# A change to a kernel

A Trainium2 kernel in raw Bass. Each change is traced through the code before it is run; then its result is given, and at the end why.

## The inputs

From the reference program:

~~~python
D_MODEL = 1024
BATCH = 1
SEQ = 512
DEPTH = 2
N_EVEN = (DEPTH + 1) // 2
N_ODD = DEPTH // 2
D_FF = 2816
RMS_EPS = 1e-6
ROPE_THETA = 10000.0
GLA_HEADS = 4
GLA_DK = 64
GLA_DV = 128
GLA_GATE_RANK = 16
GLA_GATE_TAU = 16.0
GLA_CHUNK = 64
POOL_WINDOWS = (2, 4, 8, 16)
POOL_GROUPS = 4
POOL_GROUP_DIM = 128
POOL_DIM = POOL_GROUPS * POOL_GROUP_DIM
ATT_HEADS = 8
ATT_KV_HEADS = 2
ATT_HEAD_DIM = 128
IDX_HEADS = 4
IDX_DIM = 64
TOPK_MAX = 256
Q_BLOCK = 128
EVEN_SIZES = (GLA_HEADS * GLA_DK, GLA_HEADS * GLA_DK, GLA_HEADS * GLA_DV, GLA_HEADS * GLA_DV, GLA_GATE_RANK, POOL_DIM)
EVEN_IN = sum(EVEN_SIZES)
EVEN_SPLITS = tuple(int(s) for s in np.cumsum(EVEN_SIZES)[:-1])
EVEN_MIX = GLA_HEADS * GLA_DV + POOL_DIM
ODD_SIZES = (ATT_HEADS * ATT_HEAD_DIM, ATT_KV_HEADS * ATT_HEAD_DIM, ATT_KV_HEADS * ATT_HEAD_DIM, IDX_HEADS * IDX_DIM, IDX_DIM, IDX_HEADS)
ODD_IN = sum(ODD_SIZES)
ODD_SPLITS = tuple(int(s) for s in np.cumsum(ODD_SIZES)[:-1])
CHUNK = 64
def setup_inputs(seed=0):
    out = dict(first_inputs(seed))
    for name, value in second_inputs(seed + 1).items():
        if name != "x":
            out[name + "_2"] = value
    return out
def setup_inputs(seed=0):
    import zlib
    import numpy as np
    out = dict(_drawn_inputs(seed))
    spreads = {}
    factors = {'ffn1_norm': 3.213,
     'ffn2_norm': 4.175,
     'gla_out_norm': 14.901,
     'pool_scale': 10.645,
     'final_norm': 2.782,
     'ada_b_2': 3.18,
     'a_norm_w_2': 3.113,
     'b_qn_w_2': 8.0,
     'b_kn_w_2': 8.0}
    for name, (base, spread) in spreads.items():
        noise = np.random.default_rng([zlib.crc32(name.encode()), seed]).standard_normal(out[name].shape)
        drawn = base * np.exp(spread * noise) if base else spread * noise
        out[name] = __import__('jax').numpy.asarray(drawn.astype(out[name].dtype))
    for name, factor in factors.items():
        out[name] = (out[name] * factor).astype(out[name].dtype)
    return out
~~~

## The kernel

This version passes the check below. Parts that the changes do not touch are left out, as marked.

~~~python
from contextlib import ExitStack
import concourse.bass as bass
from concourse import mybir
ALU = mybir.AluOpType
ACT = mybir.ActivationFunctionType
AX = mybir.AxisListType
F32 = mybir.dt.float32
F32R = mybir.dt.float32r
I32 = mybir.dt.int32
P = 128
T = 512
D = 1024
KT = D // P
TT = T // P
FF = 2816
FT = FF // P
# ... lines 17 to 31 left out
FOX_HEADS, FOX_DH = 16, 64
INV_BLOCK = 16
INV_PART = 64
# ... lines 35 to 40 stand in the diff
GDN_B_ALL, GDN_T_ALL = 1 + (6 + 2) * GDN_QK, 1 + (6 + KT) * GDN_QK
FOX_P = 1 + 4 * (FOX_HEADS // 2)
ADA_P = 2 * 3 * KT
ADA_FFNS, ADA_TURNS = (2, 3), 6
STAGES = [("ffn0", FFN_B, FFN_T), ("gla", GLA_P + KT, GLA_P + KT), ("ffn1", FFN_B, FFN_T), ("ffn2", FFN_B, FFN_T),
          ("dsa", DSA_P + KT, DSA_P + KT), ("ffn3", FFN_B, FFN_T),
          ("gdn", GDN_B_ALL, GDN_T_ALL), ("fox", FOX_P + KT, FOX_P + KT)]
BASE, _b, _t = {}, 0, 0
for _n, _nb, _nt in STAGES:
    BASE[_n] = (_b, _t)
# ... lines 51 to 55 left out
        first = BASE[f"ffn{f}"][0] + AHEAD
        n += max(0, min(b - first, 4 * ADA_TURNS))
    return n
def raw_of(b):
    return b + ada_loads_before(b)
R_FFN1, R_MIX, R_FFN2, R_FINAL, R_NORM2, R_FINAL2 = 0, 16, 32, 48, 56, 72
R_GLAN, R_POOLS, R_GATEB, R_GDNN, R_C, R_QN, R_KN, R_INV128, R_INV64 = 80, 84, 88, 90, 91, 99, 100, 101, 102
R_CONV, R_ADAB = P, 2 * P
class Steps:
    def __init__(self, sem, names, lead=0):
        self.sem, self.names, self.n, self.lead = sem, list(names), len(names), lead
        self.at = {name: k + 1 + lead for k, name in enumerate(self.names)}
# ... lines 68 to 73 left out
    def after(self, name, turn=0):
        return self.sem, turn * self.n + self.at[name]
    def turns_before(self, turn):
        return self.sem, turn * self.n + self.lead
def col(i, n=1, step=T):
    return bass.ds(i * step, n * step)
def first_and_second_block(nc, a, out):
    with ExitStack() as ctx:
        def sem(name):
            return ctx.enter_context(nc.semaphore(name))
# ... lines 84 to 88 left out
        hres = sb("hres", KT * T)
        x_hi, x_lo = sb("x_hi", KT * T, F32R), sb("x_lo", KT * T, F32R)
        w_raw = [sb(f"w_raw{s}", D) for s in range(RAW)]
        w_hi = [sb(f"w_hi{s}", D, F32R) for s in range(SPLIT)]
        w_lo = [sb(f"w_lo{s}", D, F32R) for s in range(SPLIT)]
        sumsq, rstd = sb("sumsq", T), sb("rstd", T)
        arena = cursor[0]
        cursor[0] += 48 * T * 4
        def tile(name, k, n=1, dt=F32):
            assert k + n <= 48
            return nc.alloc_sbuf_tensor_at(name, [P, n * T], dt, offset=arena + k * T * 4)
        h_hi, h_lo = tile("h_hi", 0, FT, F32R), tile("h_lo", FT, FT, F32R)
        gate_s = [tile(f"gate_s{s}", 44 + s) for s in range(2)]
        prod = [tile(f"prod{s}", 46 + s) for s in range(2)]
# ... lines 103 to 127 left out
        cond = sb("cond", KT)
        mod = sb("mod", ADA_P)
        gain2 = sb("gain2", 3 * KT)
# ... lines 131 to 136 stand in the diff
        w_loaded = [sem(f"w_loaded{s}") for s in range(RAW)]
        part_loaded = sem("part_loaded")
        w_hi_done = sem("w_hi_done")
        w_lo_done = sem("w_lo_done")
        block_done = sem("block_done")
        tile_free = sem("tile_free")
# ... lines 143 to 152 left out
        weighted_done, shift_log, total_log = sem("weighted_done"), sem("shift_log"), sem("total_log")
        xn_done, x_hi_done, x_ready = sem("xn_done"), sem("x_hi_done"), sem("x_ready")
# ... lines 155 to 160 stand in the diff
        out_normed, out_turned, out_stored = (sem(n) for n in ("out_normed", "out_turned", "out_stored"))
        out_taken = [sem(f"out_taken{h}") for h in range(2)]
        block = ctx.enter_context(nc.Block())
        pe_, act_, dve_, pool_, sp_ = nc.tensor, nc.scalar, nc.vector, nc.gpsimd, nc.sync
        def load_raw(sp, raw, src, i=0, n=0, cols=(0, P), kts=KT):
            sp.wait_ge(w_lo_done, raw + 1 + i * n)
            dst = w_raw[raw % RAW].rearrange("p (k c) -> p k c", c=P)[:, 0:kts, cols[0]:cols[1]]
            sp.dma_start(dst, src).then_inc(w_loaded[raw % RAW], 16)
        def load(sp, b, src, i=0, n=0, cols=(0, P), kts=KT):
            load_raw(sp, raw_of(b), src, i, n, cols, kts)
        def load_parts(sp, b, before, parts):
            raw = raw_of(b)
            sp.wait_ge(w_lo_done, raw + 1)
            for k, (src, (c0, c1)) in enumerate(parts):
                dst = w_raw[raw % RAW].rearrange("p (k c) -> p k c", c=P)[:, :, c0:c1]
                if k < len(parts) - 1:
                    sp.dma_start(dst, src).then_inc(part_loaded, 16)
                    sp.wait_ge(part_loaded, 16 * (before + k + 1))
                else:
                    sp.dma_start(dst, src).then_inc(w_loaded[raw % RAW], 16)
        def loaded(raw, i=0, n=0):
            return w_loaded[raw % RAW], 16 * (raw // RAW + 1) + i * (16 * n // RAW)
        def split_hi(act, b, i=0, n=0, raws=None):
            raw = raw_of(b)
            act.wait_ge(*loaded(raw, i, n if raws is None else raws))
            act.wait_ge(block_done, b + 1 + i * n)
            act.activation(w_hi[b % SPLIT][:], w_raw[raw % RAW][:], ACT.Copy).then_inc(w_hi_done, 1)
        def split_lo(dve, b, i=0, n=0):
            dve.wait_ge(w_hi_done, b + 1 + i * n)
            s = b % SPLIT
            dve.tensor_tensor(w_lo[s][:], w_raw[raw_of(b) % RAW][:], w_hi[s][:].bitcast(F32), ALU.subtract).then_inc(w_lo_done, 1)
        def products(pe, b, out, rhs_hi, rhs_lo, kts, first, last, i=0, n=0, part=None, parts=2, raws=None, low=None):
            if not part:
                pe.wait_ge(w_lo_done, RAW + raw_of(b) + 1 + i * (n if raws is None else raws))
            s = b % SPLIT
            for kk, kt in enumerate(kts):
# ... lines 197 to 199 left out
                for m, (lhs, rhs) in enumerate(((w_hi[s], rhs_hi), (w_hi[s], rhs_lo), (w_lo[s], rhs_hi))):
                    if low is not None and m == 1:
                        pe.wait_ge(x_ready, low)
                    mm = pe.matmul(out, lhs[:, w], rhs(kt), start=first and kk == 0 and m == 0,
                                   stop=last and kk == len(kts) - 1 and m == 2)
            if part is None or part == parts - 1:
                mm.then_inc(block_done, 1)
        def x_of(buf):
            return lambda kt: buf[:, kt * T:kt * T + T]
        def weight_cols(w, i, k0=0, k1=KT):
            return w.rearrange("(k p) n -> p k n", p=P)[:, k0:k1, i]
# ... lines 211 to 224 left out
        def project_pe(pe, run, b0, t0, count, r=None, begun=0):
            def one(u, i, n, part=None):
                if not part:
                    pe.wait_ge(tile_free, t0 + u + 1 + i * n)
                products(pe, b0 + u, bank[(t0 + u) % BANKS][:], x_of(x_hi), x_of(x_lo), range(KT), True, True, i, n, part)
            if not begun:
                first_product(pe, run, b0, t0)
                begun = 1
# ... lines 233 to 250 left out
        def first_product(pe, run, b0, t0, count=1):
            for k in range(KT):
                pe.wait_ge(x_hi_done, KT * run + k + 1)
                for u in range(count):
                    if k == 0:
                        pe.wait_ge(tile_free, t0 + u + 1)
                    products(pe, b0 + u, bank[(t0 + u) % BANKS][:], x_of(x_hi), x_of(x_lo), range(KT), True, True, part=k, parts=KT,
                             low=None if u else KT * run + k + 1)
        def project_dve(dve, b0, t0, count, take):
            def one(u, i, n):
                split_lo(dve, b0 + u + AHEAD, i, n)
                dve.wait_ge(block_done, SPLIT + b0 + u + 1 + i * n)
                take(u + i * n, bank[(t0 + u) % BANKS][:]).then_inc(tile_free, 1)
# ... lines 264 to 273 left out
        def down_act(act, b0, kts, after, begun=0):
# ... lines 275 to 291 left out
        def down_dve(dve, b0, t0, kts, scale, after=None, begun=0):
# ... lines 293 to 407 left out
        def fold_hi(act, gain, k, ready, count0):
            act.wait_ge(ready, count0 + k)
            x = slice(k * T, k * T + T)
            act.activation(x_hi[:, x], hres[:, x], ACT.Copy, scale=gain[:, k:k + 1]).then_inc(x_hi_done, 1)
# ... lines 412 to 416 left out
        def fold_dve(dve, gain, run, ready, count0):
            def after(k):
                dve.wait_ge(ready, count0 + k)
                dve.wait_ge(x_hi_done, KT * run + k + 1)
                x = slice(k * T, k * T + T)
                dve.scalar_tensor_tensor(x_lo[:, x], hres[:, x], gain[:, k:k + 1], x_hi[:, x].bitcast(F32),
                                         ALU.mult, ALU.subtract).then_inc(x_ready, 1)
# ... lines 424 to 427 left out
        def folded_act(act, r):
# ... lines 429 to 432 left out
            act.activation(rstd[:], bank[4][:], ACT.Copy).then_inc(rstd_done, 1)
# ... lines 434 to 437 left out
        def norm_act(act, r, run, shift):
# ... lines 439 to 444 left out
            for k in range(KT):
                act.wait_ge(xn_done, KT * (run - FOLDED) + k + 1)
                act.activation(x_hi[:, k * T:k * T + T], xn[k % 2][:], ACT.Identity, bias=shift[:, k:k + 1]).then_inc(x_hi_done, 1)
# ... lines 448 to 450 left out
        def norm_dve(dve, r, run, gain, shift):
            dve.wait_ge(rstd_in_bank, roots_in_bank(r))
            def low(k):
                dve.wait_ge(x_hi_done, KT * run + k + 1)
                hi = x_hi[:, k * T:k * T + T].bitcast(F32)
                dve.scalar_tensor_tensor(x_lo[:, k * T:k * T + T], xn[k % 2][:], shift[:, k:k + 1], hi,
                                         ALU.add, ALU.subtract).then_inc(x_ready, 1)
            for k in range(KT):
                if k >= 2:
                    low(k - 2)
                    dve.wait_ge(x_ready, KT * run + k - 1)
# ... lines 462 to 471 left out
        def ada_of(f):
            return f in ADA_FFNS
        def ffn_sp(sp, f, wi, wo, behind=None):
            b0, _ = BASE[f"ffn{f}"]
            def own(o, i=0, n=0, raws=0):
                src = weight_cols(wi, bass.ds(i * (n // 2 * P) + o // 2 * P + o % 2 * FF, P))
                load_raw(sp, raw_of(b0 + o), src, i, raws)
            for o in range(AHEAD):
                own(o)
                if behind:
                    behind(o)
            turns = ADA_TURNS if ada_of(f) else 0
            if turns:
                m = ADA_FFNS.index(f)
                with sp.Fori(0, turns) as i:
                    for u in range(4):
# ... lines 488 to 493 stand in the diff
            for o in range(o0 + (2 * FT - o0) // 4 * 4, 2 * FT):
                own(o)
            down_sp(sp, wo, b0 + 2 * FT, FT)
        def ada_multiply(dve, f, u, i):
            n0 = ADA_FFNS.index(f) * 4 * ADA_TURNS + u
            raw = raw_of(BASE[f"ffn{f}"][0] + AHEAD + u) + 1
            dve.wait_ge(*loaded(raw, i, 8))
            dve.wait_ge(ada_added, 1 + 3 * n0 + i * 12)
            by_tile = [P, TT, P]
            x = w_raw[raw % RAW][:, :].rearrange("p (k c) -> p k c", c=P)
# ... lines 504 to 506 left out
            dve.tensor_tensor(ada_hi[:, :].rearrange("p (k c) -> p k c", c=P), x[:, TT:KT, :], c[:, TT:KT, :].to_broadcast(by_tile),
                              ALU.mult).then_inc(w_lo_done, 1)
            return raw
        def ada_pool(pool, f):
            n0 = ADA_FFNS.index(f) * 4 * ADA_TURNS
            with pool.Fori(0, ADA_TURNS) as i:
                for u in range(4):
                    raw = raw_of(BASE[f"ffn{f}"][0] + AHEAD + u) + 1
                    pool.wait_ge(w_lo_done, RAW + raw + 1 + i * 8)
                    pool.wait_ge(ada_summed, n0 + u + 1 + i * 4)
                    for k, (dst, x, y) in enumerate(((ada_lo[:], ada_lo[:], ada_hi[:]),
                                                     (ada_lo[:, 0:2 * P], ada_lo[:, 0:2 * P], ada_lo[:, 2 * P:T]),
                                                     (ada_sum[u][:], ada_lo[:, 0:P], ada_lo[:, P:2 * P]))):
                        pool.tensor_tensor(dst, x, y, ALU.add).then_inc(ada_added, 1)
# ... lines 521 to 526 left out
        def ada_dve(dve, f):
# ... lines 528 to 535 left out
            if m == 0:
                dve.wait_ge(gain_done, 1)
                dve.tensor_tensor(gain2[:, 2 * KT:3 * KT], gain2[:, 0:KT], par[:, R_FINAL:R_FINAL + KT], ALU.mult).then_inc(gain_done, 1)
                dve.tensor_tensor(sw[:], par[:, R_FINAL:R_FINAL + KT], par[:, R_FINAL:R_FINAL + KT], ALU.mult).then_inc(sw_squared, 1)
# ... lines 540 to 546 stand in the diff
                    if column is not None:
                        ada_column(pe, f, *column)
                    if not part:
                        pe.wait_ge(tile_free, t0 + o + 1 + i * 4)
                    products(pe, b0 + o, bank[(t0 + o) % BANKS][:], x_of(x_hi), x_of(x_lo), range(KT), True, True, i, 4, part, raws=raws)
                first_product(pe, run, b0, t0)
                one(1, part=0)
                total_pe(pe, r)
                one(1, part=1)
                one(2)
                one(3)
                with pe.Fori(0, ADA_TURNS - 1) as i:
                    for u in range(4):
                        one(4 + u, i, raws=8, column=(u, i))
                for u in range(4):
                    one(4 * ADA_TURNS + u, column=(u, 0, ADA_TURNS - 1))
                with pe.Fori(0, FT // 2 - ADA_TURNS - 1) as i:
                    for u in range(4):
                        one(4 * ADA_TURNS + 4 + u, i)
            down_pe(pe, b0 + 2 * FT, t0 + 2 * FT, FT, h_hi, h_lo, h_ready, FT * f + FT)
        def ffn_turns(eng, f, body):
            turns = ADA_TURNS if ada_of(f) else 0
            if turns:
                with eng.Fori(0, turns) as i:
# ... lines 571 to 577 stand in the diff
                for s in range(2):
                    pair = FT * f + 2 * turn0 + s + 1
                    act.wait_ge(tile_free, BANKS + t0 + o0 + 2 * s + 1 + i * 4)
                    act.activation(gate_s[s][:], gate_s[s][:], ACT.Silu).then_inc(silu_done, 1)
                    split_hi(act, b0 + o0 + 2 * s + 1 + AHEAD, i, 4, raws)
                    split_hi(act, b0 + o0 + 2 * s + 2 + AHEAD, i, 4, raws)
# ... lines 584 to 590 stand in the diff
            folded_dve(dve, r)
            if first:
                first(dve)
            def turn(o0, raws, turn0, i, ada):
                for s in range(2):
                    pair = FT * f + 2 * turn0 + s + 1
                    o = o0 + 2 * s
                    split_lo(dve, b0 + o + AHEAD, i, 4)
                    if ada:
                        ada_multiply(dve, f, 2 * s, i)
                    dve.wait_ge(block_done, SPLIT + b0 + o + 1 + i * 4)
                    dve.tensor_tensor(gate_s[s][:], bank[(t0 + o) % BANKS][:], rstd[:], ALU.mult).then_inc(tile_free, 1)
                    split_lo(dve, b0 + o + 1 + AHEAD, i, 4)
                    if ada:
                        ada_multiply(dve, f, 2 * s + 1, i)
                    dve.wait_ge(block_done, SPLIT + b0 + o + 2 + i * 4)
                    dve.tensor_tensor(prod[s][:], bank[(t0 + o + 1) % BANKS][:], rstd[:], ALU.mult).then_inc(tile_free, 1)
                    dve.wait_ge(silu_done, pair + i * 2)
                    dve.wait_ge(tile_free, BANKS + t0 + o + 2 + i * 4)
                    dve.tensor_tensor(prod[s][:], prod[s][:], gate_s[s][:], ALU.mult).then_inc(prod_done, 1)
# ... lines 611 to 620 stand in the diff
        gla_v_all = tile("gla_v_all", 41, TT)
        GLA_BLOCKS = ("a", "k0", "k1", "q0", "q1", "v0", "v1", "v2", "v3", "u3", "u2", "u1", "u0", "g0", "g1", "g2", "g3")
        GLA_COL = {"q": 0, "k": 256, "v": 512, "g": 1024, "a": 1536, "u": 1552}
        class Gla:
            b0, t0 = BASE["gla"]
# ... lines 626 to 628 left out
            zb, az, cum, rel = ([tile(f"gla_{n}{m}", 33 + 2 * k + m) for m in range(2)]
                                for k, n in enumerate(("zb", "az", "cum", "rel")))
# ... lines 631 to 673 left out
        def gla_pe(pe, run, r):
            G, s = Gla, Gla.pe
            def project(n, part=None):
                if not part:
                    pe.wait_ge(tile_free, G.t0 + GLA_BLOCKS.index(n) + 1)
# ... lines 679 to 795 left out
            def part(q, kts, first, last):
# ... lines 797 to 817 left out
        def gla_act(act, r, after):
# ... lines 819 to 875 left out
            def high(h):
                act.wait_ge(*G.dve.after(f"og{h}" if h < 4 else f"pw{h - 4}"))
                act.activation(h_hi[:, h * T:h * T + T], G.out(h)[:], ACT.Copy).then_inc(*s.done(f"hi{h}"))
# ... lines 879 to 981 left out
            def low(h):
                dve.wait_ge(*G.act.after(f"hi{h}"))
                x = slice(h * T, h * T + T)
                dve.tensor_tensor(h_lo[:, x], G.out(h)[:], h_hi[:, x].bitcast(F32), ALU.subtract).then_inc(*s.done(f"lo{h}"))
# ... lines 986 to 1142 left out
            def index(t):
                for h in range(IDX_HEADS):
                    x = slice(64 * (h % 2), 64 * (h % 2) + 64)
                    if t > 1:
                        pe.wait_ge(*S.act.after(f"rl{t - 1}{h}"))
                    pe.matmul(bank[4 + h][:], S.qi[h // 2][x, t * P:t * P + P], S.kk[x, :], start=True, stop=True).then_inc(*s.done(f"is{t}{h}"))
# ... lines 1149 to 1257 left out
            def high(n):
                t, _, g, _ = dsa_unit(n * DSA_GROUP)
                act.wait_ge(*H.pe.after(f"pv{n * DSA_GROUP + DSA_GROUP - 1}"))
                act.activation(by_heads(h_hi, t, g), heads3(dsa_out(n)), ACT.Copy).then_inc(*H.act.done(f"hi{n}"))
# ... lines 1262 to 1366 left out
            def low(n):
                t, _, g, _ = dsa_unit(n * DSA_GROUP)
                dve.wait_ge(*H.act.after(f"hi{n}"))
                dve.tensor_tensor(by_heads(h_lo, t, g), heads3(dsa_out(n)), by_heads(h_hi, t, g).bitcast(F32), ALU.subtract).then_inc(*H.dve.done(f"lo{n}"))
# ... lines 1371 to 1426 left out
            o_hi, o_lo = ([tile(f"gdn_o_{n}{h}", k + h, dt=F32R) for h in range(2)] for n, k in (("hi", 0), ("lo", 2)))
# ... lines 1428 to 1554 left out
            def turn(j, p, i, at):
                for n in at.block:
                    if p is None and n in GDN_EARLY:
                        pass
                    elif n in ("q", "k", "v0", "v1"):
                        of_pair(at, n, j + 1, i)
                    elif n == "Oa":
                        of_out(at, p, i)
                    elif n != "Ob":
                        of_pair(at, n, j, i)
                    if n == "v1":
                        rows_read(j)
                        rows_of(j + 1)
# ... lines 1568 to 1765 left out
        GDN_CONV = ("q", "k", "v0", "v1")
        def gdn_act(act, after):
# ... lines 1768 to 1786 left out
            def silu(u, i, at, odd):
                x = gdn_conv(u, odd)
                act.wait_ge(*at.taken(GDN_CONV[u], i))
                act.activation(x[:], x[:], ACT.Silu).then_inc(*(N.act if u < 2 else N.act_v).done(f"cs{u}"))
# ... lines 1791 to 1855 left out
            def inverse_roots(p):
                O = GdnOut
                spread_roots(p, O)
            def gate(h, through, src, before):
                act.wait_ge(*through)
                act.wait_ge(*before)
                act.activation(G.zs[h][:], src[:], ACT.Silu).then_inc(tile_free, 1)
            def high(p):
                for h in range(2):
                    act.wait_ge(*GdnOut.dve.after(f"o_{h}", p))
                    act.activation(G.o_hi[h][:], G.sq[h][:], ACT.Copy).then_inc(*GdnOut.act.done(f"hi_{h}"))
# ... lines 1867 to 1971 left out
            dve.scalar_tensor_tensor(G.x[r, :], G.x[r, :], 0.0, G.ax[r, :], ALU.max, ALU.add).then_inc(*s.done("sp"))
# ... lines 1973 to 2027 left out
            def low(p):
                for h in range(2):
                    dve.wait_ge(*GdnOut.act.after(f"hi_{h}", p))
                    dve.tensor_tensor(G.o_lo[h][:], G.sq[h][:], G.o_hi[h][:].bitcast(F32), ALU.subtract).then_inc(*GdnOut.dve.done(f"lo_{h}"))
# ... lines 2032 to 2110 left out
                dve.tensor_copy(G.T[a, :, a], halves(first(0)[a])).then_inc(*done("at"))
# ... lines 2112 to 2433 left out
        def fox_act(act, after):
# ... lines 2435 to 2457 left out
            def turn(j, i, m, last):
# ... lines 2459 to 2482 left out
        def fox_dve(dve, after):
# ... lines 2484 to 2487 left out
            for n in range(16):
# ... lines 2489 to 2495 left out
                if n == 9:
                    for h in range(2):
                        other = fox_rows(h)[1]
                        one = ones[other, 0:1].to_broadcast([64, T])
# ... lines 2500 to 2502 left out
                    for q in (32, 96):
                        low = dve.scalar_tensor_tensor(F.c_parts[q:q + 32, :], F.cum[q:q + 32, :], -(FOX_DH ** 0.5), F.hi48[q:q + 32, :].bitcast(F32),
# ... lines 2505 to 2507 left out
            def turn(j, i, m, last):
# ... lines 2509 to 2511 left out
                def gate():
                    dve.wait_ge(*H.pe.after("v", j))
                    dve.wait_ge(*H.act.after("zs", j))
                    dve.tensor_tensor(F.gated[:], bank[6][:], F.z[m][:], ALU.mult).then_inc(*H.dve.done("ga"))
# ... lines 2516 to 2529 left out
                dve.tensor_tensor(h_lo[:, col(j)], F.gated[:], h_hi[:, col(j)].bitcast(F32), ALU.subtract).then_inc(*H.dve.done("lo"))
            fox_turns(dve, turn)
            down_dve(dve, F.b0 + FOX_P, F.t0 + FOX_P, KT, mod[:, 5 * KT:6 * KT], after, 1)
        def fox_pool(pool):
# ... lines 2534 to 2537 left out
            def turn(j, i, m, last):
                for u in H.units:
                    pool.wait_ge(*H.dve.after(f"ri{u}", j))
                    pool.tensor_tensor(fox_p(u), fox_p(u), rinv[:, u:u + 1].to_broadcast([P, fox_keys(u)]), ALU.mult).then_inc(*H.pool.done(f"pn{u}"))
                if not last:
                    fox_next_pool(pool, j + 1)
# ... lines 2544 to 2554 left out
        def rows(src):
            src = src.flatten()
            return src.rearrange("(r c) -> r c", c=P)
        def start_rows(sp):
            sp.wait_ge(rows_zeroed, 1)
            for name, r in ROWS[1:]:
                src = rows(a[name])
# ... lines 2562 to 2578 left out
        def start_act(act):
            act.preload_act_table_set("natural_log_exp_and_others")
            name, r = ROWS[0]
            src = rows(a[name])
# ... lines 2583 to 2676 left out
        def start_dve(dve):
# ... lines 2678 to 2691 left out
            low = fold_dve(dve, gain(R_FFN1), 0, x_taken, 1)
            for k in range(KT + 1):
                if k < KT:
                    dve.wait_ge(x_turned, k + 1)
                    dve.tensor_copy(hres[:, k * T:k * T + T], bank[5 + k % 2][:]).then_inc(x_taken, 1)
# ... lines 2697 to 2723 left out
        def end_act(act, r):
            gain = par[:, R_FINAL2:R_FINAL2 + KT]
            def after(k):
# ... lines 2727 to 2732 left out
                act.activation(y_T[:, x], hres[:, x], ACT.Copy, scale=gain[:, k:k + 1]).then_inc(out_normed, 1)
# ... lines 2734 to 2764 left out
        def gain(r):
            return par[:, r:r + KT]
# ... lines 2767 to 2781 left out
            fox_sp(sp)
            end_sp(sp)
# ... lines 2784 to 2792 stand in the diff
            dsa_pool(pool)
            sums_pool(pool, 5)
# ... lines 2795 to 2802 left out
        @block.scalar
        def _(act):
# ... lines 2805 to 2813 stand in the diff
            ffn_act(act, 3, 5, squares_act(act, 6, "ffn3"))
            norm_act(act, 6, 6, mod[:, 0:KT])
# ... lines 2816 to 2819 left out
            end_rows(act, 8, 1, lambda out, x, s: act.activation(out, x, ACT.Copy, scale=s))
        @block.vector
        def _(dve):
            def fold(gain, run, name):
                return fold_dve(dve, gain, run, tile_free, resid(name))
# ... lines 2825 to 2874 left out
~~~

## The check

Each version is built for the chip and then run in the instruction-level simulator with its race detector on. The run must end, and the outputs must be finite and agree with the reference within bounds. A version can fail by a data race, a semaphore race, a deadlock, NaN or inf, wrong values, a read of memory that it has not written, or a refusal by the build. The simulator fills memory that was never written with NaN and refuses most reads of bytes that still belong to an earlier tile.

## Change 1, to the kernel above

~~~diff
--- before.py
+++ after.py
@@ -35,6 +35,9 @@
 RAW, SPLIT, BANKS = 4, 4, 4
 AHEAD = 3
 OUT3 = 3
+SEVEN = (0, 1)
+SEVEN_AT, SEVEN_N = 4, 10
+HT = T // 2
 FFN_B, FFN_T = 2 * FT + OUT3 * KT, 2 * FT + KT
 GLA_P = 17
 DSA_P = 15
@@ -131,6 +134,11 @@
         sw = sb("sw", KT)
         assert cursor[0] <= 229344, cursor[0]
         stage_rows = [tile(f"stage_rows{k}", 16 + k) for k in range(3)]
+        x_part = tile("x_part", 4, KT)
+        t_hi = [tile(f"t_hi{c}", FT + 14 + 2 * c, 2, F32R) for c in range(4)]
+        t_lo = [tile(f"t_lo{c}", 14 + 2 * c, 2, F32R) for c in range(4)]
+        w_both, w_all = tile("w_both", 13), tile("w_all", FT + 13)
+        p7_copy = [sumsq[:, 0:HT], sumsq[:, HT:T]]
         x_in = tile("x_in", 0, 8)
         causal = tile("causal", 20)[:, 0:P]
         bank = [ctx.enter_context(nc.psum_tensor(f"bank{k}", [P, T], F32)) for k in range(8)]
@@ -155,6 +163,13 @@
         silu_done, prod_done = sem("silu_done"), sem("prod_done")
         h_hi_done, h_ready = sem("h_hi_done"), sem("h_ready")
         ada_made, ada_added, ada_summed = sem("ada_made"), sem("ada_added"), sem("ada_summed")
+        part_made, part_added, part_hi, part_lo = sem("part_made"), sem("part_added"), sem("part_hi"), sem("part_lo")
+        left_hi, both_hi, row_hi, low_hi, all_hi = (sem(f"{n}_hi") for n in ("left", "both", "row", "low", "all"))
+        left_lo, both_lo, row_lo, low_lo, all_lo = (sem(f"{n}_lo") for n in ("left", "both", "row", "low", "all"))
+        both_added, three_added, low_added, all_added = (sem(f"{n}_added") for n in ("both", "three", "low", "all"))
+        p1_done, p7_done, p2_done, p3_done, p4_done = (sem(f"p{n}_done") for n in (1, 7, 2, 3, 4))
+        p1_copied, p7_copied, p7_joined, first_taken, last_joined, up_scaled = (
+            sem(n) for n in ("p1_copied", "p7_copied", "p7_joined", "first_taken", "last_joined", "up_scaled"))
         normed = sem("normed")
         mod_done = sem("mod_done")
         gain_done = sem("gain_done")
@@ -488,6 +503,13 @@
                         own(AHEAD + u, i, 4, 8)
                         load_raw(sp, raw_of(b0 + AHEAD + u) + 1, weight_cols(a["ada_w_2"][m], bass.ds(i * (4 * P) + u * P, P)), i, 8)
             o0 = AHEAD + 4 * turns
+            if f in SEVEN:
+                for o in range(AHEAD, 2 * SEVEN_AT):
+                    own(o)
+                for n in range(SEVEN_N + 2):
+                    at = (SEVEN_AT + n) * P
+                    seven_sp(sp, f, n, lambda m: weight_cols(wi, slice(m * FF + at, m * FF + at + P)))
+                o0 = 2 * (SEVEN_AT + SEVEN_N + 2)
             with sp.Fori(0, (2 * FT - o0) // 4) as i:
                 for u in range(4):
                     own(o0 + u, i, 4, 4)
@@ -540,7 +562,23 @@
                 dve.wait_ge(gain_done, 2)
         def ffn_pe(pe, f, run, r, begun=0):
             b0, t0 = BASE[f"ffn{f}"]
-            if not ada_of(f):
+            if f in SEVEN:
+                def one(u, i=0, n=0, part=None):
+                    if not part:
+                        pe.wait_ge(tile_free, t0 + u + 1 + i * n)
+                    products(pe, b0 + u, bank[(t0 + u) % BANKS][:], x_of(x_hi), x_of(x_lo), range(KT), True, True, i, n, part)
+                project_pe(pe, run, b0, t0, 4, r, begun)
+                for u in range(4, 2 * SEVEN_AT - 1):
+                    one(u)
+                first_and_seventh_pe(pe, f, 0, 1)
+                seven_pe(pe, f, one)
+                o = 2 * (SEVEN_AT + SEVEN_N)
+                for u in range(1, 4):
+                    one(o + u)
+                with pe.Fori(1, (2 * FT - o) // 4) as i:
+                    for u in range(4):
+                        one(o + u, i, 4)
+            elif not ada_of(f):
                 project_pe(pe, run, b0, t0, 2 * FT, r, begun)
             else:
                 def one(o, i=0, turns=0, raws=4, column=None, part=None):
@@ -571,7 +609,7 @@
                     body(0, 8, 0, i, True)
             with eng.Fori(0, FT // 2 - turns) as i:
                 body(4 * turns, 4, turns, i, False)
-        def ffn_act(act, f, r, after):
+        def ffn_act(act, f, r, after, gain=None):
             b0, t0 = BASE[f"ffn{f}"]
             folded_act(act, r)
             def turn(o0, raws, turn0, i, ada):
@@ -584,7 +622,17 @@
                     act.wait_ge(prod_done, pair + i * 2)
                     act.activation(h_hi[:, col(i * 2 + 2 * turn0 + s)], prod[s][:], ACT.Copy).then_inc(h_hi_done, 1)
             split_hi(act, b0 + AHEAD)
-            ffn_turns(act, f, turn)
+            if f in SEVEN:
+                parts_act(act, f, gain)
+                for k in range(SEVEN_AT // 2 - 1):
+                    turn(4 * k, 4, k, 0, False)
+                parts_hi(act, f)
+                seven_act(act, f)
+                k = (SEVEN_AT + SEVEN_N) // 2
+                with act.Fori(0, FT // 2 - k) as i:
+                    turn(4 * k, 4, k, i, False)
+            else:
+                ffn_turns(act, f, turn)
             down_act(act, b0 + 2 * FT, FT, after, 1)
         def ffn_dve(dve, f, r, after, first=None):
             b0, t0 = BASE[f"ffn{f}"]
@@ -611,10 +659,394 @@
                     dve.wait_ge(h_hi_done, pair + i * 2)
                     h = col(i * 2 + 2 * turn0 + s)
                     dve.tensor_tensor(h_lo[:, h], prod[s][:], h_hi[:, h].bitcast(F32), ALU.subtract).then_inc(h_ready, 1)
-            ffn_turns(dve, f, turn)
+            if f in SEVEN:
+                for k in range(SEVEN_AT // 2 - 1):
+                    turn(4 * k, 4, k, 0, False)
+                parts_lo(dve, f)
+                seven_dve(dve, f)
+                k = (SEVEN_AT + SEVEN_N) // 2
+                with dve.Fori(0, FT // 2 - k) as i:
+                    turn(4 * k, 4, k, i, False)
+            else:
+                ffn_turns(dve, f, turn)
             if ada_of(f):
                 ada_dve(dve, f)
             down_dve(dve, b0 + 2 * FT, t0 + 2 * FT, FT, 0.5, after)
+        def seven(f):
+            return SEVEN.index(f) * SEVEN_N
+        def seven_block(f, n):
+            return BASE[f"ffn{f}"][0] + 2 * (SEVEN_AT + n)
+        def seven_tile(f, n):
+            return BASE[f"ffn{f}"][1] + 2 * (SEVEN_AT + n)
+        def seven_banks(f, n):
+            t = seven_tile(f, n)
+            return bank[t % BANKS], bank[(t + 1) % BANKS]
+        T1, T2 = slice(0, HT), slice(HT, T)
+        def seven_pair(f, n):
+            return FT * f + SEVEN_AT + n + 1
+        def slot_of(f, k):
+            return (seven_block(f, 0) + k) % SPLIT
+        LEFT_H, RIGHT_H = slice(0, T), slice(T, 2 * T)
+        def seven_sp(sp, f, n, src):
+            raw = raw_of(seven_block(f, n))
+            c = seven(f) + n - 2
+            for m in range(2):
+                if n >= 2:
+                    if m == 0:
+                        sp.wait_ge(all_added, c + 1)
+                        sp.wait_ge(row_lo, c + 1)
+                    else:
+                        sp.wait_ge(low_lo, c + 1)
+                else:
+                    sp.wait_ge(w_lo_done, raw + m + 1)
+                dst = w_raw[(raw + m) % RAW].rearrange("p (k c) -> p k c", c=P)
+                sp.dma_start(dst, src(m)).then_inc(w_loaded[(raw + m) % RAW], 16)
+        def parts_act(act, f, gain):
+            for k in range(KT):
+                act.activation(x_part[:, k * T:k * T + T], hres[:, k * T:k * T + T], ACT.Copy, scale=gain[:, k:k + 1]).then_inc(part_made, 1)
+        def quarter(buf, k, t):
+            return buf[:, 4 * k * T:(4 * k + 4) * T].rearrange("p (k c) -> p k c", c=T)[:, :, t]
+        PARTS = ((1, T2), (0, T2), (0, T1), (1, T1))
+        def parts_pool(pool, f):
+            c = 4 * SEVEN.index(f)
+            b11, b12, b21, b22 = (quarter(x_part, k, t) for k in range(2) for t in (T1, T2))
+            pool.wait_ge(part_made, KT * (SEVEN.index(f) + 1))
+            pool.tensor_tensor(b22, b22, b12, ALU.subtract).then_inc(part_added, 1)
+            pool.tensor_tensor(b12, b11, b12, ALU.subtract).then_inc(part_added, 1)
+            pool.wait_ge(part_added, c + 1)
+            pool.tensor_tensor(b11, b22, b11, ALU.add).then_inc(part_added, 1)
+            pool.wait_ge(part_added, c + 3)
+            pool.tensor_tensor(b21, b11, b21, ALU.subtract).then_inc(part_added, 1)
+        def fourths(buf):
+            return buf[:, :].rearrange("p (k c) -> p k c", c=HT)
+        def parts_hi(act, f):
+            for m, (k, t) in enumerate(PARTS):
+                act.wait_ge(part_added, 4 * SEVEN.index(f) + m + 1)
+                act.activation(fourths(t_hi[m]), quarter(x_part, k, t), ACT.Copy, scale=-1.0 if m == 2 else 1.0).then_inc(part_hi, 1)
+        def parts_lo(dve, f):
+            for m, (k, t) in enumerate(PARTS):
+                dve.wait_ge(part_hi, 4 * SEVEN.index(f) + m + 1)
+                x, hi = quarter(x_part, k, t), fourths(t_hi[m]).bitcast(F32)
+                if m == 2:
+                    dve.scalar_tensor_tensor(fourths(t_lo[m]), x, -1.0, hi, ALU.mult, ALU.subtract).then_inc(part_lo, 1)
+                else:
+                    dve.tensor_tensor(fourths(t_lo[m]), x, hi, ALU.subtract).then_inc(part_lo, 1)
+        def seven_group(pe, slot, h, x, out, first=False):
+            hi, lo = w_hi[slot], w_lo[slot]
+            x_h, x_l = x
+            for k in range(4):
+                w = slice(h * T + k * P, h * T + k * P + P)
+                for m, (lhs, rhs) in enumerate(((hi, x_h), (hi, x_l), (lo, x_h))):
+                    mm = pe.matmul(out, lhs[:, w], rhs[:, k, :], start=first and k == 0 and m == 0, stop=k == 3 and m == 2, skip_group_check=True)
+            return mm
+        def part_pair(m):
+            return fourths(t_hi[m]), fourths(t_lo[m])
+        def own_pair(k, t):
+            return quarter(x_hi, k, t), quarter(x_lo, k, t)
+        def first_and_seventh_pe(pe, f, n, which):
+            c = seven(f) + n
+            A, B = seven_banks(f, n)
+            if which == 1:
+                if n >= 2:
+                    pe.wait_ge(first_taken, c - 1)
+                    pe.wait_ge(last_joined, c - 1)
+                else:
+                    pe.wait_ge(tile_free, seven_tile(f, n) + 1)
+                pe.wait_ge(left_lo, c + 1)
+                seven_group(pe, slot_of(f, 1), 1, own_pair(0, T1), A[:, T1], True).then_inc(p1_done, 1)
+            else:
+                if n == 0:
+                    pe.wait_ge(part_lo, 4 * SEVEN.index(f) + 4)
+                pe.wait_ge(both_lo, c + 1)
+                seven_group(pe, slot_of(f, 2), 0, part_pair(0), A[:, T2]).then_inc(p7_done, 1)
+        def last_pe(pe, f, n):
+            c = seven(f) + n
+            pe.wait_ge(all_lo, c + 1)
+            pe.wait_ge(last_joined, c + 1)
+            pe.wait_ge(tile_free, BANKS + seven_tile(f, n) + 1)
+            seven_group(pe, slot_of(f, 1), 0, own_pair(1, T2), seven_banks(f, n)[1][:, T1]).then_inc(p3_done, 1)
+        def seven_pe(pe, f, one):
+            one(7, part=0)
+            first_and_seventh_pe(pe, f, 0, 7)
+            one(7, part=1)
+            for n in range(SEVEN_N):
+                c = seven(f) + n
+                A, B = seven_banks(f, n)
+                pe.wait_ge(row_lo, c + 1)
+                pe.wait_ge(p1_copied, c + 1)
+                seven_group(pe, slot_of(f, 0), 0, part_pair(2), B[:, T1])
+                pe.wait_ge(p7_copied, c + 1)
+                seven_group(pe, slot_of(f, 0), 1, own_pair(1, T1), A[:, T1]).then_inc(p2_done, 1)
+                if n:
+                    last_pe(pe, f, n - 1)
+                if n + 1 < SEVEN_N:
+                    first_and_seventh_pe(pe, f, n + 1, 1)
+                    first_and_seventh_pe(pe, f, n + 1, 7)
+                pe.wait_ge(low_lo, c + 1)
+                pe.wait_ge(p7_joined, c + 1)
+                seven_group(pe, slot_of(f, 3), 0, part_pair(1), B[:, T1])
+                seven_group(pe, slot_of(f, 3), 1, part_pair(3), B[:, T2]).then_inc(p4_done, 1)
+            pe.sem_inc(block_done, 2 * SEVEN_N)
+            o = 2 * (SEVEN_AT + SEVEN_N)
+            one(o, part=0)
+            last_pe(pe, f, SEVEN_N - 1)
+            one(o, part=1)
+        def left_act(act, f, n):
+            b = seven_block(f, n)
+            act.wait_ge(*loaded(raw_of(b)))
+            if n:
+                act.wait_ge(p1_done, seven(f) + n)
+            else:
+                act.wait_ge(block_done, b - 3 + SPLIT + 1)
+            act.activation(w_hi[slot_of(f, 1)][:, RIGHT_H], w_raw[raw_of(b) % RAW][:, LEFT_H], ACT.Copy).then_inc(left_hi, 1)
+        def both_act(act, f, n):
+            c = seven(f) + n
+            act.wait_ge(both_added, c + 1)
+            if n:
+                act.wait_ge(p7_done, c)
+            else:
+                act.wait_ge(block_done, seven_block(f, 0) - 2 + SPLIT + 1)
+            act.activation(w_hi[slot_of(f, 2)][:, LEFT_H], w_both[:], ACT.Copy).then_inc(both_hi, 1)
+        def row_act(act, f, n):
+            c, b = seven(f) + n, seven_block(f, n)
+            act.wait_ge(three_added, c + 1)
+            if n:
+                act.wait_ge(p2_done, c)
+            else:
+                act.wait_ge(block_done, b - 4 + SPLIT + 1)
+            act.activation(w_hi[slot_of(f, 0)][:], w_raw[raw_of(b) % RAW][:], ACT.Copy).then_inc(row_hi, 1)
+        def low_act(act, f, n):
+            c, b = seven(f) + n, seven_block(f, n)
+            act.wait_ge(low_added, c + 1)
+            if n:
+                act.wait_ge(p4_done, c)
+            else:
+                act.wait_ge(block_done, b - 1 + SPLIT + 1)
+            act.activation(w_hi[slot_of(f, 3)][:], w_raw[(raw_of(b) + 1) % RAW][:], ACT.Copy).then_inc(low_hi, 1)
+        def all_act(act, f, n):
+            c = seven(f) + n
+            act.wait_ge(all_added, c + 1)
+            if n:
+                act.wait_ge(p3_done, c)
+            act.activation(w_hi[slot_of(f, 1)][:, LEFT_H], w_all[:], ACT.Copy).then_inc(all_hi, 1)
+        def copy_act(act, f, n):
+            A, B = seven_banks(f, n)
+            act.wait_ge(p7_done, seven(f) + n + 1)
+            act.wait_ge(tile_free, seven_tile(f, n) + 2)
+            act.activation(B[:, T1], A[:, T1], ACT.Copy).then_inc(p1_copied, 1)
+            if n >= 2:
+                act.wait_ge(last_joined, seven(f) + n - 1)
+            act.activation(p7_copy[n % 2], A[:, T2], ACT.Copy).then_inc(p7_copied, 1)
+        def seven_silu(act, f, n):
+            s = (SEVEN_AT + n) % 2
+            act.wait_ge(tile_free, BANKS + seven_tile(f, n) + 2)
+            act.activation(gate_s[s][:], gate_s[s][:], ACT.Silu).then_inc(silu_done, 1)
+        def seven_h_hi(act, f, n):
+            act.wait_ge(prod_done, seven_pair(f, n))
+            act.activation(h_hi[:, col(SEVEN_AT + n)], prod[(SEVEN_AT + n) % 2][:], ACT.Copy).then_inc(h_hi_done, 1)
+        def next_hi(act, f, k):
+            b = seven_block(f, SEVEN_N) + k
+            c = seven(f) + SEVEN_N
+            act.wait_ge(*loaded(raw_of(b)))
+            act.wait_ge((p2_done, p3_done, p7_done, p4_done)[k], c)
+            act.activation(w_hi[b % SPLIT][:], w_raw[raw_of(b) % RAW][:], ACT.Copy).then_inc(w_hi_done, 1)
+        def seven_act(act, f):
+            o0 = 2 * SEVEN_AT - 4
+            pair = FT * f + SEVEN_AT - 1
+            def silu(s):
+                act.wait_ge(tile_free, BANKS + BASE[f"ffn{f}"][1] + o0 + 2 * s + 1)
+                act.activation(gate_s[s][:], gate_s[s][:], ACT.Silu).then_inc(silu_done, 1)
+            def high(s):
+                act.wait_ge(prod_done, pair + s)
+                act.activation(h_hi[:, col(SEVEN_AT - 2 + s)], prod[s][:], ACT.Copy).then_inc(h_hi_done, 1)
+            silu(0)
+            left_act(act, f, 0)
+            high(0)
+            both_act(act, f, 0)
+            row_act(act, f, 0)
+            silu(1)
+            left_act(act, f, 1)
+            copy_act(act, f, 0)
+            both_act(act, f, 1)
+            low_act(act, f, 0)
+            high(1)
+            for n in range(SEVEN_N):
+                if n + 1 < SEVEN_N:
+                    row_act(act, f, n + 1)
+                else:
+                    act.sem_inc(w_hi_done, 2 * SEVEN_N)
+                    next_hi(act, f, 0)
+                all_act(act, f, n)
+                if n:
+                    seven_silu(act, f, n - 1)
+                if n + 2 < SEVEN_N:
+                    left_act(act, f, n + 2)
+                if n + 1 < SEVEN_N:
+                    copy_act(act, f, n + 1)
+                if n:
+                    seven_h_hi(act, f, n - 1)
+                if n + 1 < SEVEN_N:
+                    low_act(act, f, n + 1)
+                if n + 2 < SEVEN_N:
+                    both_act(act, f, n + 2)
+            next_hi(act, f, 1)
+            seven_silu(act, f, SEVEN_N - 1)
+            next_hi(act, f, 2)
+            seven_h_hi(act, f, SEVEN_N - 1)
+            next_hi(act, f, 3)
+        def left_dve(dve, f, n):
+            dve.wait_ge(left_hi, seven(f) + n + 1)
+            k = slot_of(f, 1)
+            dve.tensor_tensor(w_lo[k][:, RIGHT_H], w_raw[raw_of(seven_block(f, n)) % RAW][:, LEFT_H], w_hi[k][:, RIGHT_H].bitcast(F32),
+                              ALU.subtract).then_inc(left_lo, 1)
+        def both_dve(dve, f, n):
+            dve.wait_ge(both_hi, seven(f) + n + 1)
+            k = slot_of(f, 2)
+            dve.tensor_tensor(w_lo[k][:, LEFT_H], w_both[:], w_hi[k][:, LEFT_H].bitcast(F32), ALU.subtract).then_inc(both_lo, 1)
+        def row_dve(dve, f, n):
+            dve.wait_ge(row_hi, seven(f) + n + 1)
+            k = slot_of(f, 0)
+            dve.tensor_tensor(w_lo[k][:], w_raw[raw_of(seven_block(f, n)) % RAW][:], w_hi[k][:].bitcast(F32), ALU.subtract).then_inc(row_lo, 1)
+        def low_dve(dve, f, n):
+            dve.wait_ge(low_hi, seven(f) + n + 1)
+            k = slot_of(f, 3)
+            dve.tensor_tensor(w_lo[k][:], w_raw[(raw_of(seven_block(f, n)) + 1) % RAW][:], w_hi[k][:].bitcast(F32), ALU.subtract).then_inc(low_lo, 1)
+        def all_dve(dve, f, n):
+            dve.wait_ge(all_hi, seven(f) + n + 1)
+            k = slot_of(f, 1)
+            dve.tensor_tensor(w_lo[k][:, LEFT_H], w_all[:], w_hi[k][:, LEFT_H].bitcast(F32), ALU.subtract).then_inc(all_lo, 1)
+        def last_dve(dve, f, n):
+            s = (SEVEN_AT + n) % 2
+            A, B = seven_banks(f, n)
+            dve.wait_ge(p4_done, seven(f) + n + 1)
+            dve.tensor_tensor(prod[s][:, T2], B[:, T1], p7_copy[n % 2], ALU.add).then_inc(last_joined, 1)
+            dve.scalar_tensor_tensor(prod[s][:, T1], B[:, T2], -1.0, rstd[:, T1], ALU.mult, ALU.mult).then_inc(tile_free, 1)
+        def join_dve(dve, f, n):
+            s = (SEVEN_AT + n) % 2
+            A, B = seven_banks(f, n)
+            dve.wait_ge(p2_done, seven(f) + n + 1)
+            dve.wait_ge(p7_copied, seven(f) + n + 1)
+            dve.tensor_tensor(B[:, T2], B[:, T1], p7_copy[n % 2], ALU.add).then_inc(p7_joined, 1)
+            dve.tensor_tensor(gate_s[s][:, T1], A[:, T1], rstd[:, T1], ALU.mult).then_inc(first_taken, 1)
+        def gate_dve(dve, f, n):
+            s = (SEVEN_AT + n) % 2
+            dve.wait_ge(p3_done, seven(f) + n + 1)
+            dve.tensor_tensor(gate_s[s][:, T2], seven_banks(f, n)[1][:, T1], rstd[:, T2], ALU.mult).then_inc(tile_free, 1)
+        def up_dve(dve, f, n):
+            s = (SEVEN_AT + n) % 2
+            dve.wait_ge(last_joined, seven(f) + n + 1)
+            dve.scalar_tensor_tensor(prod[s][:, T2], prod[s][:, T2], -1.0, rstd[:, T2], ALU.mult, ALU.mult).then_inc(up_scaled, 1)
+        def product_dve(dve, f, n):
+            s = (SEVEN_AT + n) % 2
+            dve.wait_ge(silu_done, seven_pair(f, n))
+            dve.wait_ge(up_scaled, seven(f) + n + 1)
+            dve.tensor_tensor(prod[s][:], prod[s][:], gate_s[s][:], ALU.mult).then_inc(prod_done, 1)
+        def h_lo_dve(dve, f, n):
+            h = col(SEVEN_AT + n)
+            dve.wait_ge(h_hi_done, seven_pair(f, n))
+            dve.tensor_tensor(h_lo[:, h], prod[(SEVEN_AT + n) % 2][:], h_hi[:, h].bitcast(F32), ALU.subtract).then_inc(h_ready, 1)
+        def seven_dve(dve, f):
+            b0, t0 = BASE[f"ffn{f}"]
+            o0 = 2 * SEVEN_AT - 4
+            pair = FT * f + SEVEN_AT - 1
+            def gate(s):
+                o = o0 + 2 * s
+                dve.wait_ge(block_done, SPLIT + b0 + o + 1)
+                dve.tensor_tensor(gate_s[s][:], bank[(t0 + o) % BANKS][:], rstd[:], ALU.mult).then_inc(tile_free, 1)
+            def up(s):
+                o = o0 + 2 * s + 1
+                dve.wait_ge(block_done, SPLIT + b0 + o + 1)
+                dve.tensor_tensor(prod[s][:], bank[(t0 + o) % BANKS][:], rstd[:], ALU.mult).then_inc(tile_free, 1)
+            def product(s):
+                dve.wait_ge(silu_done, pair + s)
+                dve.wait_ge(tile_free, BANKS + t0 + o0 + 2 * s + 2)
+                dve.tensor_tensor(prod[s][:], prod[s][:], gate_s[s][:], ALU.mult).then_inc(prod_done, 1)
+            def low(s):
+                h = col(SEVEN_AT - 2 + s)
+                dve.wait_ge(h_hi_done, pair + s)
+                dve.tensor_tensor(h_lo[:, h], prod[s][:], h_hi[:, h].bitcast(F32), ALU.subtract).then_inc(h_ready, 1)
+            split_lo(dve, b0 + 2 * SEVEN_AT - 1)
+            gate(0)
+            left_dve(dve, f, 0)
+            up(0)
+            product(0)
+            both_dve(dve, f, 0)
+            low(0)
+            row_dve(dve, f, 0)
+            gate(1)
+            left_dve(dve, f, 1)
+            up(1)
+            product(1)
+            both_dve(dve, f, 1)
+            for n in range(SEVEN_N):
+                if n:
+                    last_dve(dve, f, n - 1)
+                low_dve(dve, f, n)
+                if n == 0:
+                    low(1)
+                if n and n + 1 < SEVEN_N:
+                    both_dve(dve, f, n + 1)
+                join_dve(dve, f, n)
+                if n + 1 < SEVEN_N:
+                    row_dve(dve, f, n + 1)
+                else:
+                    dve.sem_inc(w_lo_done, 2 * SEVEN_N)
+                    split_lo(dve, seven_block(f, SEVEN_N))
+                if n:
+                    gate_dve(dve, f, n - 1)
+                all_dve(dve, f, n)
+                if n:
+                    up_dve(dve, f, n - 1)
+                if n + 2 < SEVEN_N:
+                    left_dve(dve, f, n + 2)
+                if n:
+                    product_dve(dve, f, n - 1)
+                    h_lo_dve(dve, f, n - 1)
+            n = SEVEN_N - 1
+            last_dve(dve, f, n)
+            gate_dve(dve, f, n)
+            up_dve(dve, f, n)
+            split_lo(dve, seven_block(f, SEVEN_N) + 1)
+            product_dve(dve, f, n)
+            split_lo(dve, seven_block(f, SEVEN_N) + 2)
+            h_lo_dve(dve, f, n)
+        def both_pool(pool, f, n):
+            c, raw = seven(f) + n, raw_of(seven_block(f, n))
+            pool.wait_ge(*loaded(raw))
+            pool.wait_ge(*loaded(raw + 1))
+            if n:
+                pool.wait_ge(both_lo, c)
+            pool.tensor_tensor(w_both[:], w_raw[raw % RAW][:, LEFT_H], w_raw[(raw + 1) % RAW][:, LEFT_H], ALU.add).then_inc(both_added, 1)
+        def three_pool(pool, f, n):
+            c, raw = seven(f) + n, raw_of(seven_block(f, n))
+            pool.wait_ge(left_lo, c + 1)
+            pool.wait_ge(both_added, c + 1)
+            pool.tensor_tensor(w_raw[raw % RAW][:, LEFT_H], w_both[:], w_raw[(raw + 1) % RAW][:, RIGHT_H], ALU.add).then_inc(three_added, 1)
+        def low_pool(pool, f, n):
+            raw = raw_of(seven_block(f, n)) + 1
+            w = w_raw[raw % RAW]
+            pool.tensor_tensor(w[:, LEFT_H], w[:, LEFT_H], w[:, RIGHT_H], ALU.add).then_inc(low_added, 1)
+        def all_pool(pool, f, n):
+            c, raw = seven(f) + n, raw_of(seven_block(f, n))
+            pool.wait_ge(three_added, c + 1)
+            if n:
+                pool.wait_ge(all_lo, c)
+            w = w_raw[raw % RAW]
+            pool.tensor_tensor(w_all[:], w[:, LEFT_H], w[:, RIGHT_H], ALU.add).then_inc(all_added, 1)
+        def seven_pool(pool, f):
+            parts_pool(pool, f)
+            for n in range(2):
+                both_pool(pool, f, n)
+                three_pool(pool, f, n)
+                low_pool(pool, f, n)
+                if n == 0:
+                    all_pool(pool, f, 0)
+            for n in range(SEVEN_N - 1):
+                all_pool(pool, f, n + 1)
+                if n + 2 < SEVEN_N:
+                    both_pool(pool, f, n + 2)
+                    three_pool(pool, f, n + 2)
+                    low_pool(pool, f, n + 2)
         def gla_windows(g):
             return [f"{n}{d}_{g}" for d in range(g + 1) for n in ("head", "sum")] + [f"cnt{g}", f"rest{g}", f"less{g}"]
         gla_qkvg = tile("gla_qkvg", 9, 12)
@@ -2784,9 +3216,11 @@
         @block.gpsimd
         def _(pool):
             start_pool(pool)
+            seven_pool(pool, 0)
             sums_pool(pool, 1)
             gla_pool(pool)
             sums_pool(pool, 2)
+            seven_pool(pool, 1)
             sums_pool(pool, 3)
             ada_pool(pool, 2)
             sums_pool(pool, 4)
@@ -2805,9 +3239,9 @@
             def fold(gain, r, name):
                 return fold_act(act, gain, r, tile_free, resid(name))
             start_act(act)
-            ffn_act(act, 0, 0, fold(gain(R_MIX), 1, "ffn0"))
+            ffn_act(act, 0, 0, fold(gain(R_MIX), 1, "ffn0"), gain(R_FFN1))
             gla_act(act, 1, fold(gain(R_FFN2), 2, "gla"))
-            ffn_act(act, 1, 2, fold(gain(R_FFN1 + KT), 3, "ffn1"))
+            ffn_act(act, 1, 2, fold(gain(R_FFN1 + KT), 3, "ffn1"), gain(R_FFN2))
             ffn_act(act, 2, 3, fold(gain(R_MIX + KT), 4, "ffn2"))
             weights_act(act)
             dsa_act(act, 4, fold(gain(R_FFN2 + KT), 5, "dsa"))
~~~

### Trace

1. Hunks in order.
 - Constants: SEVEN=(0,1), SEVEN_AT=4, SEVEN_N=10, HT=256.
 - Arena aliases: x_part tiles 4-11, t_lo 14-21, t_hi 36-43, w_both 13, w_all 35; p7_copy is the two halves of sumsq.
 - 29 new semaphores.
 - ffn_sp: own(3..7), seven_sp for n=0..11, then o0=32.
 - ffn_pe: blocks 0-7, seven products for ten pairs, then blocks 28-43.
 - ffn_act and ffn_dve: one ordinary turn, the seven section, then four turns from k=7.
 - Helpers on PE, ACT, DVE, Pool and SP.
 - Pool gets seven_pool(0) and seven_pool(1); ACT passes gain(R_FFN1) and gain(R_FFN2).

2. Algebra. Let A11, A12 be gate left and right, A21, A22 up left and right, B the quarters of x. Pool makes both=A11+A21, three=both+A22, low=A21+A22, all=three+A12. The parts are m0=B22-B12, m1=B11-B12, m2=-(B22-B12+B11), m3=(B22-B12+B11)-B21. With the up rows negated this is Winograd's scheme: P1=A11·B11, P7=both·m0, P6=three·m2, P5=low·m1, P3=all·B22, and A22·m3 equals -P4. Gate T1=P1+P2, gate T2=P1+P6+P5+P3. Negated up T1=P1+P6+P7-P4, and T2=P1+P6+P5+P7. `last_dve` and `up_dve` multiply by -1.0. The signs hold.

3. Written bits. Do P7 and P6 accumulate correctly? P1 starts bank A with `first=True`, clearing the whole bank's bits; P7 then overwrites A[T2], and P2 adds to A[T1]. B gets no start: ACT writes P1 into B[T1] and P6 adds to it. By the Trainium skill's PSUM page an ACT write leaves the bits alone, so they must already be set. For n=0, B last held tile 5, written over all 512 columns with start=True; for n=1 it held tile 7. Nothing starts B until block 28 or later, so the bits stay set for P5, P4 and P3, including over the DVE write of B[T2].

4. Banks, ffn0: n=0 has A=0, B=1; n=1 has A=2, B=3. In ffn1 t0=77, so tile 85 gives A=1, B=2, then A=3, B=0. Pairs stay disjoint.
 - copy_act(n) waits p7_done before reading A, and tile_free tile+2. For n=2 in ffn0 that is 14 = 4+8+2, which is gate_dve(0), B's last reader.
 - P2 waits p7_copied, so ACT has left A. join_dve waits p2_done; P5 waits p7_joined.
 - P3 waits last_joined and tile_free 4+tile+1, the second read in last_dve.
 - P1(n+1) waits first_taken and last_joined of n-1.
 No two engines meet in a bank.

5. Do the weight slots get overwritten early? Slot 1 RIGHT waits p1_done and slot 1 LEFT p3_done; slot 2 waits p7_done, slot 0 p2_done, slot 3 p4_done. For n=0 they wait for blocks b-3, b-2, b-4, b-1, the same slots' previous owners. all_act(0) follows left_act(0), which waited for block 5. The lo writes follow the hi writes behind the same waits. Closed.

6. Raw buffers. seven_sp m=0 waits all_added and row_lo of n-2; m=1 waits low_lo. Readers of the first are left, both, row and all, and three writes its LEFT half: left_lo precedes three_added, which precedes row, so all are covered. The second's readers are both, three and low; low_lo follows them. three_pool overwrites LEFT only after left_lo. n=0,1 wait w_lo_done raw+m+1, releasing blocks 4-7. n=10,11 fetch blocks 28-31, one load each, matching `loaded`.

7. Bulk counts. w_lo_done stands at 4+b0+8; sem_inc 20 gives 4+b0+28, and split_lo(28) makes b0+33, what PE and own(32) wait for. w_hi_done reaches b0+28, then next_hi(0) gives b0+29. block_done reaches 4+b0+28. Could a sequencer increment fire before the compute ahead of it? Yes, but block 7 ended long before, as PE had to pass p7_joined of n=9, and no waiter uses the skipped values for P-products. No false wait.

8. Arena. x_part is last read in parts_lo, before h_hi column 4 is written in n=0. w_both is column 13 of h_hi: seven_h_hi(9) waits product_dve(9), after both_dve(9) on DVE. w_all is column 13 of h_lo: h_lo_dve(9) follows all_dve(9), which waits all_hi. Column 14 onward overwrites t_lo and t_hi after ACT's next_hi(3), which waits for the last p4_done. In ffn0 x_part covers x_in tiles 4-7, but hres is complete, so the transposes read them. Reads of stage_rows 1 and 2 lie in omitted lines. In ffn1 the GLA down products are complete when hres is ready.

9. sumsq. The old total feeds rstd, which folded_act awaits before copy_act writes. Each half is reused only when last_joined of n-2 is met. The next sums depend on residuals made after the last up tile.

10. Pool parts: op 3 waits op 1 and op 4 waits op 3. Op 2 overwrites b12 behind op 1's read, with no wait between them. Each operand is SBUF, so legal for GpSimd. DVE joins have one PSUM input each.

11. gate_s and prod. join_dve(n) writes gate_s T1 after product_dve(n-2); last_dve(n) writes prod after h_lo_dve(n-2), which awaited h_hi_done. product waits silu_done and up_scaled; silu waits tile_free 4+tile+2, hence gate T2, and T1 before it. Same-engine read-after-write has a wait in each case.

12. Deadlock at entry. PE after block 6 wants left_lo 1: ACT silu(0) follows gate(0), which needs block 4. copy(0) wants P7, needing both_lo 1 and part_lo 4, both reachable. left(1) wants p1_done 1; three(1) wants left_lo 2. n=0: join needs row_lo 1 and copies; row(1) needs p2(0); left(2) needs raws released by all_added 1, row_lo 1, low_lo 1 and p1(1). All precede.

13. Middle, n=1: last(0) needs p4(0); both_dve(2) needs both_act(2), behind low_act(1), which needs p4(0); gate(0) needs p3(0), issued after P2(1); row(2) needs left_lo 3 from iteration 0. Exit: split_lo(28) needs next_hi(0) after p2(9); one(28, part 0) needs tile 24 free, given by last_dve(8); P3(9) needs last_joined 10, after p4(9); next_hi(1) needs P3(9), and split_lo(29) follows gate(9). No cycle.

14. Loop bounds: SP (44-32)/4=3, PE 1..3 after blocks 28-31, ACT and DVE 22//2-7=4. Pair numbers in the k=7 turns start at FT*f+15, one past n=9's 14. The omitted part of project_pe with count 4 and the total semaphore count cannot be judged.

15. Nothing found fails. The riskiest new access is P6 accumulating on ACT's copy in B[T1]: closed for bits by the full-width start of tile 5 or 7, and for order by `pe.wait_ge(p1_copied, c + 1)`. The forecast is a pass, with residual doubt in the omitted lines.

Verdict before the run: it passes the check (chance of passing: 83 in 100).

### Result

The version passed the check. It also gave the right result on a Trainium2 chip.

## Why change 1 passed

A near version failed with a data race:

~~~text
PsumBankConflict: PSUM bank conflict (core 0): PE WRITE(bank0) and the earlier Activation READ(bank0) both use PSUM bank 0, partitions 0-31, and nothing orders them: the earlier instruction is Activation instruction #53 and engine PE is only synchronized with Activation instructions through #52.
Prior Instruction I-3218 : ACT Activation out=[dt.float32@sumsq_64_set:[[512, 128], [1, 256]]] in=[dt.float32@bank0_set+256:[[512, 128], [1, 256]], 0, 1, 0] func=ActivationFunctionType.Copy  update:S[p7_copied]++1
[cut]
~~~

From that version to this one:

~~~diff
--- before.py
+++ after.py
@@ -776,4 +776,5 @@
                 pe.wait_ge(p1_copied, c + 1)
                 seven_group(pe, slot_of(f, 0), 0, part_pair(2), B[:, T1])
+                pe.wait_ge(p7_copied, c + 1)
                 seven_group(pe, slot_of(f, 0), 1, own_pair(1, T1), A[:, T1]).then_inc(p2_done, 1)
                 if n:
~~~

The tight place is bank A of each pair, which PE and ACT share. PE puts P1 in `A[:, T1]` and P7 in `A[:, T2]`. ACT copies the first half with `act.activation(B[:, T1], A[:, T1], ACT.Copy)`, then the second with `act.activation(p7_copy[n % 2], A[:, T2], ACT.Copy).then_inc(p7_copied, 1)`. PE then adds P2 into `A[:, T1]`. The columns of P2 and of the second copy differ, but the bank and partitions do not, and the Trainium skill's PSUM page asks for a guard by bank and quadrant, not by address.

`pe.wait_ge(p1_copied, c + 1)` covers only the first copy. The near version had nothing more before P2. Its message names ACT instruction #53, reading bank0 at +256 into `sumsq` and updating `p7_copied`, with PE synchronised only through #52, which is likely the first copy. Bank 0 is A of pair 0 in ffn0, since tile 8 % 4 is 0. `join_dve` waits for `p7_copied` too, but that holds DVE, not PE. The added `pe.wait_ge(p7_copied, c + 1)` orders P2 after the copy.

The products themselves are exact algebra: sums of the seven products give both halves of gate and negated up, and `-1.0` restores the sign.

The trace in hindsight. The forecast was right. Step 4 decided it: "P2 waits p7_copied, so ACT has left A" is the line whose absence fails in the near version. Step 15 picked another access, P6 on ACT's copy in `B[:, T1]`, as the riskiest.

One step is false. Step 12 says "left(2) needs raws released by all_added 1, row_lo 1, low_lo 1". `left_act` waits `loaded(raw_of(b))`, the first buffer alone, which SP issues after `all_added` and `row_lo`; `low_lo` holds only the second buffer. The order still has no cycle.

Steps 8 and 9 rested partly on left-out lines, for the stage rows, the end of the GLA products and the old total in `sumsq`. The pass settles step 14's doubts about the left-out part of `project_pe` and the semaphore total for this build.

To carry over. When PE accumulates again into a PSUM bank that another engine is copying out in several instructions, check that PE waits for the last of those copies, even where the columns differ, and that the wait stands on PE's own queue.
